# A change to a kernel

A Trainium2 kernel in raw Bass. Each change is traced through the code before it is run; then its result is given, and at the end why.

## The inputs

From the reference program:

~~~python
D_MODEL = 1024
BATCH = 1
SEQ = 1024
DEPTH = 2
N_MIXERS = 4
BLOCK = 128
CONV_K = 4
ROPE_THETA = 10000.0
EPS = 1e-6
LN_EPS = 1e-5
DEEPNORM_ALPHA = (2 * DEPTH) ** 0.25
DEEPNORM_BETA = (8 * DEPTH) ** -0.25
GDN_HEADS = 8
GDN_DK = 128
GDN_DV = 128
GDN_CHUNK = 64
GDN_QK = GDN_HEADS * GDN_DK
GDN_V = GDN_HEADS * GDN_DV
GDN_CONV = 2 * GDN_QK + GDN_V
GDN_IN = GDN_CONV + GDN_V + 2 * GDN_HEADS
SWA_HEADS = 16
SWA_KV_HEADS = 2
SWA_HD = 64
SWA_WINDOW = 128
SWA_Q = SWA_HEADS * SWA_HD
SWA_KV = SWA_KV_HEADS * SWA_HD
SWA_IN = SWA_Q + 2 * SWA_KV + SWA_Q
FOX_HEADS = 16
FOX_HD = 64
FOX_W = FOX_HEADS * FOX_HD
FOX_IN = 4 * FOX_W + FOX_HEADS
MLSTM_HEADS = 8
MLSTM_DQK = 64
MLSTM_DV = 128
MLSTM_CHUNK = 64
MLSTM_QKW = MLSTM_HEADS * MLSTM_DQK
MLSTM_V = MLSTM_HEADS * MLSTM_DV
MLSTM_IN = 2 * MLSTM_QKW + 3 * MLSTM_V + 2 * MLSTM_HEADS
kernel_name = "hybrid_interleaved_gdn_swa_fox_mlstm"
~~~

The reference program's inputs, by name, type and shape:

~~~text
x: float32 [1, 1024, 1024]
a_w_in: float32 [1, 1024, 4112]
a_conv: float32 [1, 4, 3072]
a_a_log: float32 [1, 8]
a_dt_bias: float32 [1, 8]
a_norm_g: float32 [1, 128]
a_w_out: float32 [1, 1024, 1024]
b_w_in: float32 [1, 1024, 2304]
b_sinks: float32 [1, 16]
b_w_out: float32 [1, 1024, 1024]
c_w_in: float32 [0, 1024, 4112]
c_f_bias: float32 [0, 16]
c_q_norm: float32 [0, 64]
c_k_norm: float32 [0, 64]
c_w_out: float32 [0, 1024, 1024]
d_w_in: float32 [0, 1024, 4112]
d_conv: float32 [0, 4, 1024]
d_gate_bias: float32 [0, 16]
d_norm_g: float32 [0, 128]
d_w_out: float32 [0, 1024, 1024]
ln_g: float32 [2, 1024]
ln_b: float32 [2, 1024]
~~~

## The kernel

This version passes the check below. Parts that the changes do not touch are left out, as marked.

~~~python
from contextlib import ExitStack
import numpy as np
import concourse.bass as bass
from concourse import mybir
F32 = mybir.dt.float32
F32R = mybir.dt.float32r
ALU = mybir.AluOpType
ACT = mybir.ActivationFunctionType
P = 128
SEQ = 1024
DM = 1024
NT = SEQ // P
NK = DM // P
HALF = 512
ALPHA = float(4 ** 0.25)
# ... lines 16 to 18 left out
GH = 8
CONV_K = 4
QKV_TILES = 3 * GH
TILES = QKV_TILES + GH
# ... lines 23 to 25 left out
SH = 16
HD = 64
# ... lines 28 to 30 left out
UNITS = SH // 4 * NT
WR = 10
SLICES = 3 * NK
PASSES = 3
GROUP = NK * PASSES
STEP = 3
AT_ROOTS, AT_SCALE, AT_OUT = 0.175, 0.185, 0.2
AT_TOKEN = (0.215, 0.25)
AT_MATRIX, AT_MATRIX_STEP = 0.29, 0.02
# ... lines 40 to 45 stand in the diff
    elif p < GH + 2:
        groups = list(range(QKV_GROUPS + GH * (p - GH), QKV_GROUPS + GH * (p - GH + 1)))
    else:
        groups = []
    last = 2 * TILES - 2
    events = []
    for i, g in enumerate(groups):
        t0 = GROUP * i
        for q in range(0, GROUP, STEP):
            events.append((t0 + q, 0, ("mm", g, q)))
        end = t0 + GROUP - 0.5
        events.append((end, 1, ("end", g, 0)))
        if g % 2 == 0 and g // 2 + 1 < TILES:
            events.append((t0 + 4, 1, ("weights", g // 2 + 1, 0)))
            if g // 2 + 2 < TILES:
                events.append((t0 + 16, 1, ("fetch", g // 2 + 2, 0)))
        if g % 2 == 0 and g // 2 + 1 < TILES:
            events.append((t0 + 9, 1, ("low", g // 2 + 1, 0)))
        for k in range(5 if g < QKV_GROUPS else 2):
            if g < last:
                events.append((end + 0.2 + k * 4.2, 2, ("piece", g, k)))
            elif k == 0:
                events.append((end + 0.2, 2, ("piece", g, k)))
    span = GROUP * max(len(groups), 1)
    slots = []
    if 0 <= p - 3 < GH or 0 <= p - 2 < GH:
# ... lines 72 to 77 stand in the diff
        slots += [(AT_TOKEN[i], ("T", i)) for i in range(2)]
        slots += [(AT_MATRIX + AT_MATRIX_STEP * c, ("M", c)) for c in range(NT + 1)]
    for r in (p - 3, p - 2):
        if 0 <= r < GH:
            blocks, inverse, scan, step = (AT_BLOCKS, AT_INVERSE, AT_SCAN, AT_SCAN_STEP) if r < GH - 1 else \
                                          (LAST_BLOCKS, LAST_INVERSE, LAST_SCAN, LAST_SCAN_STEP)
            items = [(blocks, ("X", 0))] + [(inverse + AT_INVERSE_STEP * i, ("L", i)) for i in range(4)]
            items += [(scan + step * (3 * c + i), ("ABC"[i], c)) for c in range(NT) for i in range(3)]
            shift = p - 2 - r
            slots += [(at - shift, (n, c, r)) for at, (n, c) in items if 0 <= at - shift < 1]
    for at, item in slots:
# ... lines 89 to 103 left out
def hybrid_trunk(nc, x, a_w_in, a_conv, a_a_log, a_dt_bias, a_norm_g, a_w_out, b_w_in, b_sinks, b_w_out,
# ... lines 105 to 107 left out
    w_out = [a_w_out[0], b_w_out[0]]
    blocks_in = nc.dram_tensor("blocks_in", [2, NT * 4, 32, 32], F32).ap()
    blocks_out = nc.dram_tensor("blocks_out", [2, NT * 4, 32, 32], F32).ap()
    ctx = ExitStack()
# ... lines 112 to 143 stand in the diff
        v_new = sbuf(st, "v_new", [P, P])
        decay = [sbuf(st, f"decay{i}", [P, P]) for i in range(2)]
        blocks = sbuf(st, "blocks", [32, 32, 32])
# ... lines 147 to 159 stand in the diff
        st.close()
        st = ExitStack()
        bT = sbuf(st, "bT", [P, NK, SEQ])
        st1 = ExitStack()
        kd = sbuf(st1, "kd", [P, 2, P + SEQ])
# ... lines 165 to 168 left out
        ws_raw = sbuf(stp, "ws_raw", [P, 2, HALF])
        ws_hi = sbuf(stp, "ws_hi", [P, WR, HALF], F32R)
        ws_lo = sbuf(stp, "ws_lo", [P, WR, HALF], F32R)
        cosr = sbuf(stp, "cosr", [P, NT, HD])
        sinr = sbuf(stp, "sinr", [P, NT, HD])
        rot = sbuf(stp, "rot", [P, 2, HALF])
        qr = sbuf(stp, "qr", [P, 2, HALF])
        stp.close()
        stz = ExitStack()
# ... lines 178 to 202 stand in the diff
        s_small = sem("s_small")
        s_xtr = sem("s_xtr")
        s_xhi = sem("s_xhi")
        s_xlo = sem("s_xlo")
# ... lines 207 to 211 left out
        s_group = sem("s_group")
# ... lines 213 to 223 left out
        s_zt = sem("s_zt")
        s_gated = sem("s_gated")
# ... lines 226 to 228 left out
        s_tr = sem("s_tr")
# ... lines 230 to 257 left out
        s_av = sem("s_av")
# ... lines 259 to 267 left out
        L = []
# ... lines 269 to 274 left out
            L[i]["wr"] = [sem(f"l{i}_wr{j}") for j in range(2)]
# ... lines 276 to 288 left out
        z_group = sem("z_group")
# ... lines 290 to 299 left out
        s_pv = sem("s_pv")
        s_ob = sem("s_ob")
        s_bg = sem("s_bg")
# ... lines 303 to 315 left out
        def _(sp):
            for t in range(NT):
                sp.dma_start(tok[:, t, :], x[0, t * P:(t + 1) * P, :]).then_inc(s_x[t], 16)
            sp.dma_start(bias2[:, 0, :], a_dt_bias[0].partition_broadcast(P)).then_inc(s_small, 16)
            sp.dma_start(bias2[:, 1, :], a_a_log[0].partition_broadcast(P)).then_inc(s_small, 16)
            sp.dma_start(norm_g[:, :], a_norm_g[0].rearrange("(p a) -> p a", a=1)).then_inc(s_small, 16)
            for i, buf in enumerate((qT[0], kT[0], qT[1])):
                sp.dma_start(buf[0:CONV_K, :], a_conv[0][:, DM * i:DM * (i + 1)]).then_inc(s_small, 16)
            for h in range(GH):
                sp.wait_ge(s_m, NT * (h + 1))
                for b in range(4):
                    sp.dma_start(blocks_in[h % 2].rearrange("(c b) j i -> b j c i", b=4)[b],
                                 nT[h % 2][32 * b:32 * b + 32, :, 32 * b:32 * b + 32]).then_inc(s_pin, 16)
                sp.wait_ge(s_pin, 64 * (h + 1))
                sp.dma_start(blocks[:, :, :], blocks_in[h % 2]).then_inc(s_pb, 16)
                sp.wait_ge(s_inv, h + 1)
                sp.dma_start(blocks_out[h % 2], blocks[:, :, :]).then_inc(s_pout, 16)
                sp.wait_ge(s_pout, 16 * (h + 1))
                if h:
                    sp.wait_ge(s_y, NT * h)
                else:
                    sp.wait_ge(s_const, 12)
                for b in range(4):
                    sp.dma_start(xT[32 * b:32 * b + 32, :, 32 * b:32 * b + 32],
# ... lines 340 to 350 stand in the diff
                sp.wait_ge(s["olo"], NK)
                sp.dma_start(lng[:, :], ln_g[i].partition_broadcast(P)).then_inc(s["params"], 16)
                sp.dma_start(lnb[:, :], ln_b[i].partition_broadcast(P)).then_inc(s["params"], 16)
                for t in range(NT):
                    if i == 0:
                        if t >= 2:
                            sp.wait_ge(s["yev"], 2 * (t - 1))
                        sp.dma_start(xres[:, t % 2, :], x[0, t * P:(t + 1) * P, :]).then_inc(s["x"][t % 2], 16)
                    else:
                        sp.wait_ge(s["ln"], t + 1)
                        sp.dma_start(out[0, t * P:(t + 1) * P, :], yr[:, t % 2, :]).then_inc(s["o"][t % 2], 16)
            out_stage(0)
            if stop == 0:
                sp.wait_ge(L[0]["ln"], NT)
                sp.dma_start(out[0].rearrange("(t p) n -> p t n", p=P), tok[:, :, :]).then_inc(s_out, 16)
                sp.wait_ge(s_out, 16)
                return
            sp.wait_ge(L[0]["xlo"], 2 * NT)
            sp.dma_start(cosr[:, :, :], rope_cos.rearrange("(t p) d -> p t d", p=P)).then_inc(q_small, 16)
            sp.dma_start(sinr[:, :, :], rope_sin.rearrange("(t p) d -> p t d", p=P)).then_inc(q_small, 16)
            sp.dma_start(sinks[:, :], b_sinks[0].partition_broadcast(P)).then_inc(q_small, 16)
            for n in range(SLICES):
                if n >= 2:
                    sp.wait_ge(q_lo, n - 1)
                bl, k = n // NK, n % NK
                c0, w = ((DM, 256), (0, HALF), (HALF, HALF))[bl]
                sp.dma_start(ws_raw[:, n % 2, 0:w], wb[k * P:(k + 1) * P, c0:c0 + w]).then_inc(q_raw[n % 2], 16)
            sp.wait_ge(q_tev, 3 * NT)
            for j in range(NK):
                if j:
                    sp.wait_ge(z_los, j)
                sp.dma_start(z_raw[:, :, :], wb_tiles[:, :, SWA_Z0 + P * j:SWA_Z0 + P * (j + 1)]).then_inc(z_rawd, 16)
            out_stage(1)
            for j in range(2):
                sp.wait_ge(L[1]["o"][j], 16 * NT // 2)
# ... lines 386 to 431 left out
        def _(pe):
            pe.wait_ge(s_const, 8)
            for t in range(NT):
                pe.wait_ge(s_x[t], 16)
                for b in range(2):
# ... lines 437 to 439 left out
                    for k in range(4):
                        mm = pe.transpose(ps[:, 4 + n % 4, k * P:(k + 1) * P],
# ... lines 442 to 444 left out
            for w in range(QKV_TILES):
                buf = (qT[0], kT[0], qT[1])[w // 8]
                mm = pe.transpose(ps[:, 2, CONV_K * w:CONV_K * (w + 1)], buf[0:CONV_K, (w % 8) * P:(w % 8 + 1) * P],
# ... lines 448 to 450 left out
            def project(g, q):
# ... lines 452 to 457 left out
                for i in range(q, q + STEP):
                    k, j = i // PASSES, i % PASSES
                    lhs = (w_hi, w_hi, w_lo)[j][w % 2]
                    rhs = (act_hi, act_lo, act_hi)[j]
                    mm = pe.matmul(ps[:, g % 2, :], lhs[:, k, :], rhs[:, k, HALF * b:HALF * (b + 1)],
# ... lines 463 to 469 left out
            for c in range(NT):
                mm = pe.transpose(ps[:, 3, 16 * c:16 * (c + 1)], gates[:, c * P:(c + 1) * P], ident[0:16, 0:16])
# ... lines 472 to 477 left out
            def token_major(h, i):
# ... lines 479 to 488 left out
                for bank, src in ((6, qT[h % 3]), (7, kT[h % 3]), (5, vT)):
                    for c in range(4):
                        mm = pe.transpose(ps[:, bank, c * P:(c + 1) * P],
                                          src[:, (4 * i + c) * P:(4 * i + c + 1) * P], ident[:, :])
                mm.then_inc(s_tr, 1)
            def scores(h, c):
# ... lines 495 to 504 left out
                cut = slice(c * P, (c + 1) * P)
# ... lines 506 to 508 left out
            def level(h, i):
# ... lines 510 to 521 left out
                for c in range(NT):
                    if i == 0:
                        for a in (0, 64):
                            b = a + 32
                            mm = pe.matmul(ps[b:b + 32, 6, 32 * c:32 * c + 32], n[a:a + 32, c, b:b + 32],
                                           xr[a:a + 32, c, 0:32], start=True, stop=True)
                    elif i == 1:
                        for a in (0, 64):
                            b = a + 32
                            mm = pe.matmul(ps[a:a + 32, 7, 32 * c:32 * c + 32], uT[b:b + 32, c, 0:32],
                                           xT[b:b + 32, c, b:b + 32], start=True, stop=True)
                        mm = pe.matmul(ps[32:64, 7, 32 * c:32 * c + 32], xT[32:64, c, 32:64], uT[32:64, c, 0:32],
                                       start=True, stop=True)
                    elif i == 2:
                        mm = pe.matmul(ps[64:128, 6, 64 * c:64 * c + 64], n[0:64, c, 64:128], xr[0:64, c, 0:64],
                                       start=True, stop=True)
                    else:
                        mm = pe.matmul(ps[0:64, 7, 64 * c:64 * c + 64], uT[64:128, c, 0:64], xT[64:128, c, 64:128],
                                       start=True, stop=True)
                mm.then_inc(s_lv, 1)
            def with_state(h, c):
                if c == 0:
                    return
                cut = slice(c * P, (c + 1) * P)
# ... lines 546 to 562 left out
            def update(h, c):
# ... lines 564 to 569 left out
                pe.matmul(ps[:, 2, P:2 * P], aT[h % 2][:, c, :], v_new[:, :], start=True, stop=True)\
                  .then_inc(s_av, 1)
            def transpose_out(h):
                pe.wait_ge(s_oscaled, h + 1)
                pe.wait_ge(s_m, NT * min(h + 2, GH))
                for b in range(2):
                    for c in range(4):
                        mm = pe.transpose(ps[:, 5 + b, c * P:(c + 1) * P], o_tok[:, 4 * b + c, :], ident[:, :])
                    mm.then_inc(s_ot, 1)
            for p, events in enumerate(PLANS):
                for kind, a, b in events:
# ... lines 581 to 588 left out
                    elif kind == "L":
                        level(b, a)
                    elif kind == "A":
                        with_state(b, a)
                    elif kind == "B":
                        solve(b, a)
                    elif kind == "C":
                        update(b, a)
            def out_stage(i):
                s = L[i]
                def turn(t):
                    pe.wait_ge(s["ln"], t + 1)
                    for b in range(2):
# ... lines 602 to 629 stand in the diff
            if stop == 0:
                return
            pe.wait_ge(L[0]["xlo"], 2 * NT)
            def project_tokens(n):
                bl, t = n // NT, n % NT
                w = (256, HALF, HALF)[bl]
                if n >= 2:
                    pe.wait_ge(q_rope, n - 1)
                for k in range(NK):
                    sl = bl * NK + k
                    if t == 0:
                        pe.wait_ge(q_lo, sl + 1)
                    for j in range(PASSES):
                        lhs = (act_hi, act_hi, act_lo)[j]
                        rhs = (ws_hi, ws_lo, ws_hi)[j]
                        mm = pe.matmul(ps[:, n % 2, 0:w], lhs[:, k, t * P:(t + 1) * P], rhs[:, sl % WR, 0:w],
                                       start=(k == 0 and j == 0), stop=(k == NK - 1 and j == PASSES - 1))
                mm.then_inc(q_group, 1)
            def turn_tokens(n):
# ... lines 649 to 651 left out
                for c in range(2 if n < NT else 4):
                    mm = pe.transpose(ps[:, 2 + n % 2, c * P:(c + 1) * P], qr[:, n % 2, c * P:(c + 1) * P], ident[:, :])
                mm.then_inc(q_tr, 1)
# ... lines 655 to 661 left out
            def logits(u):
# ... lines 663 to 665 left out
                for i in range(4):
                    r = 64 * (i % 2)
                    mm = pe.matmul(ps[:, 2 + i % 2, 256 * (i // 2):256 * (i // 2 + 1)],
                                   bT[r:r + 64, 2 * jj + i // 2, n * P:(n + 1) * P],
                                   kd[r:r + 64, jj // 2, n * P:(n + 2) * P], start=True, stop=True)
                mm.then_inc(s_s, 1)
            def project_gate(u):
# ... lines 673 to 678 left out
                for i in range(12 * (u % 2), 12 * (u % 2) + 12):
                    k, q = i // PASSES, i % PASSES
                    lhs = (z_hi, z_hi, z_lo)[q][j % 2]
                    rhs = (act_hi, act_lo, act_hi)[q]
                    mm = pe.matmul(ps[:, g % 2, :], lhs[:, k, :], rhs[:, k, HALF * b:HALF * (b + 1)],
# ... lines 684 to 686 left out
            def turn_probs(u):
                pe.wait_ge(s_norm, u + 1)
                for w, done in ((0, s_pe0), (1, s_pe1)):
                    if u >= 1:
                        pe.wait_ge(done, u)
                    for i in range(4):
                        mm = pe.transpose(ps[:, 4 + w, i * P:(i + 1) * P], logit[:, u % 2, i, w * P:(w + 1) * P],
                                          ident[:, :])
                    mm.then_inc(s_pt, 1)
            def values(u):
# ... lines 697 to 702 left out
                for e in range(2):
                    for w in range(2):
                        mm = pe.matmul(ps[64 * e:64 * e + 64, 6 + u % 2, 0:256].rearrange("p (a q) -> p a q", a=2),
# ... lines 706 to 718 left out
        def _(act):
# ... lines 720 to 759 left out
            def evacuate(g):
                b = g % 2
                act.wait_ge(s_group, g + 3)
                if g >= QKV_GROUPS:
# ... lines 764 to 767 left out
                    act.activation(th[:, :], ps[:, b, :], ACT.Tanh, scale=0.5).then_inc(s_zth, 1)
# ... lines 769 to 776 left out
                act.activation(xs[:, b, CONV_K - 1:], ps[:, b, :], ACT.Copy).then_inc(s_evac, 1)
            def gate_tanh(g):
# ... lines 779 to 781 left out
                act.activation(th[:, :], conv[:, :], ACT.Tanh).then_inc(s_th, 1)
            def token_major(h, i):
                act.wait_ge(s_tr, 2 * h + i + 1)
                if h >= 2:
                    act.wait_ge(s_av, NT * (h - 1))
# ... lines 787 to 792 left out
                act.activation(v_tok[h % 2][:, 4 * i:4 * i + 4, :],
                               ps[:, 5, :].rearrange("p (c q) -> p c q", c=4), ACT.Copy).then_inc(s_tev, 1)
                act.wait_ge(s_kd, 2 * h + i + 1)
                for q in range(4):
# ... lines 797 to 799 left out
                    act.activation(sq_junk[:, 1, :], ps[:, 7, q * P:(q + 1) * P], ACT.Square,
                                         accum_out=sc["ssk"][:, h, c:c + 1]).then_inc(s_sk, 1)
            def squares(h, c):
                act.wait_ge(s_o, NT * h + c + 1)
                if NT * h + c >= 2:
# ... lines 805 to 814 stand in the diff
                        gate_tanh(a)
                    elif kind == "weights":
                        high(a)
                    elif kind == "fetch":
                        fetch(a)
                    elif kind == "T":
                        token_major(h, a)
                    elif kind == "OF":
# ... lines 823 to 825 left out
                        if o + 1 < GH:
# ... lines 827 to 837 left out
                    elif kind == "L" and a == 0:
                        act.wait_ge(s_lv, 4 * r + 1)
                        src = ps[:, 6, 0:256].rearrange("p (c j) -> p c j", c=NT)
                        act.activation(uT[32:64, :, 0:32], src[32:64], ACT.Copy)
                        act.activation(uT[96:128, :, 0:32], src[96:128], ACT.Copy).then_inc(s_ut, 1)
                    elif kind == "L" and a == 2:
                        act.wait_ge(s_lv, 4 * r + 3)
                        act.activation(uT[64:128, :, :], ps[64:128, 6, :].rearrange("p (c j) -> p c j", c=NT),
                                       ACT.Copy).then_inc(s_ut, 1)
                    elif kind == "A" and a >= 1:
                        act.wait_ge(s_qs, 7 * r + a)
                        act.activation(q_state[:, :], ps[:, 3, 0:P], ACT.Copy, scale=sc["exp"][:, r, a:a + 1])\
                           .then_inc(s_oq, 1)
                        squares(r, a - 1)
                    elif kind == "B":
                        act.wait_ge(s_y, NT * r + a + 1)
                        act.activation(v_new[:, :], ps[:, 3, P:2 * P], ACT.Copy, scale=sc["cj"][:, r, a:a + 1])\
                           .then_inc(s_vnew, 1)
                    elif kind == "C" and a == NT - 1:
# ... lines 857 to 883 stand in the diff
                    act.activation(mv[:, t % 2, 3:4], mv[:, t % 2, 2:3], ACT.Sqrt).then_inc(s["sqrt"], 1)
                    if i == 0 and t >= 1:
                        high_x(t - 1)
# ... lines 887 to 891 left out
            act.wait_ge(L[0]["xlo"], 2 * NT)
            def high_slice(n):
                w = 256 if n < NK else HALF
                act.wait_ge(q_raw[n % 2], 16 * (n // 2 + 1))
                if n >= WR:
                    act.wait_ge(q_group, NT * ((n - WR) // NK + 1))
                act.activation(ws_hi[:, n % WR, 0:w], ws_raw[:, n % 2, 0:w], ACT.Copy).then_inc(q_hi, 1)
# ... lines 899 to 914 left out
            def high_gate(j):
                act.wait_ge(z_rawd, 16 * (j + 1))
                if j >= 2:
                    act.wait_ge(z_group, 2 * (j - 1))
                act.activation(z_hi[j % 2][:, :, :], z_raw[:, :, :], ACT.Copy).then_inc(z_his, 1)
            high_gate(0)
            for u in range(UNITS + 2):
# ... lines 922 to 927 left out
                if 1 <= u <= UNITS:
                    v = u - 1
                    act.wait_ge(s_pt, 2 * v + 1)
                    if v >= 2:
                        act.wait_ge(s_pv, v - 1)
                    act.activation(prob[:, v % 2, 0], ps[:, 4, :].rearrange("p (i q) -> p i q", i=4), ACT.Copy)\
                       .then_inc(s_pe0, 1)
                if u < UNITS and u % 2:
                    g = u // 2
                    act.wait_ge(z_group, g + 1)
                    if g:
                        act.wait_ge(z_t, g)
# ... lines 940 to 945 stand in the diff
            own = Link(dve, s_dve)
            def low(w):
                dve.wait_ge(s_whi, w + 2)
                dve.tensor_tensor(w_lo[w % 2][:, :, :], w_raw[:, :, :], w_hi[w % 2][:, :, :].bitcast(F32),
                                  ALU.subtract).then_inc(s_wlo, 1)
            low(-1)
            for n in range(2 * NT):
                dve.wait_ge(s_xhi, n + 1)
                t, b = n // 2, n % 2
                cut = (slice(None), slice(4 * b, 4 * b + 4), slice(t * P, (t + 1) * P))
                dve.tensor_tensor(act_lo[cut], ps[:, 4 + n % 4, :].rearrange("p (k q) -> p k q", k=4),
                                  act_hi[cut].bitcast(F32), ALU.subtract).then_inc(s_xlo, 1)
# ... lines 958 to 966 left out
            dve.tensor_scalar(gt[:, 0], lg[:, 0:GH, :], -1.0, 80.0, ALU.mult, ALU.min).then_inc(s_gd, 1)
# ... lines 968 to 985 left out
            dve.tensor_tensor(gt[:, 1], gt[:, 0], sc["gc"][:, :, :], ALU.subtract).then_inc(s_gd, 1)
# ... lines 987 to 989 left out
            def piece(g, k):
# ... lines 991 to 1024 left out
                else:
                    dve.wait_ge(s_th, g + 1)
                    kind = w % 3
                    if kind == 2:
                        if h >= 1:
                            dve.wait_ge(s_tr, 2 * h)
# ... lines 1031 to 1049 left out
            def exponents(h, c):
# ... lines 1051 to 1053 left out
                dve.scalar_tensor_tensor(decay[c % 2][:, :], ps[:, 7, 0:P], sc["gc"][:, h, c:c + 1], causal[:, :],
                                         ALU.subtract, ALU.min).then_inc(s_dp, 1)
            def matrices(h, c):
                dve.wait_ge(s_dt, NT * h + c + 1)
                dve.wait_ge(s_kk, NT * h + c + 1)
                bank = 5 + c % 2
                if c == 0:
                    own.wait()
                own.next(dve.scalar_tensor_tensor(nT[h % 2][:, c, :], ps[:, bank, 0:P], sc["ncj"][:, h, c:c + 1],
# ... lines 1063 to 1072 stand in the diff
                        low(a)
                    elif kind == "OF":
                        if o >= 0:
                            dve.wait_ge(s_sso, NT * (o + 1))
                            dve.scalar_tensor_tensor(sc["sso"][:, o, :], sc["sso"][:, o, :], 1.0 / P,
                                                     sc["aq"][:, o, :], ALU.mult, ALU.add).then_inc(s_of, 1)
                    elif kind == "T":
                        dve.wait_ge(s_tr, 2 * h + a + 1)
                        if h >= 2:
                            dve.wait_ge(s_av, NT * (h - 1))
                        dve.tensor_tensor(k_dec[h % 2][:, 4 * a:4 * a + 4, :],
# ... lines 1084 to 1114 left out
                    elif kind == "L" and a == 1:
                        dve.wait_ge(s_lv, 4 * r + 2)
                        src = ps[:, 7, 0:256].rearrange("p (c j) -> p c j", c=NT)
                        dve.tensor_copy(xT[0:32, :, 32:64], src[0:32])
                        dve.tensor_copy(xT[64:96, :, 96:128], src[64:96])
                        dve.tensor_copy(xr[32:64, :, 0:32], src[32:64]).then_inc(s_xl, 1)
# ... lines 1121 to 1124 left out
                    elif kind == "A" and a >= 1:
# ... lines 1126 to 1128 left out
                        dve.scalar_tensor_tensor(resid[:, :], ps[:, 2, 0:P], sc["nexp"][:, r, a:a + 1],
                                                 v_tok[r % 2][:, a, :], ALU.mult, ALU.add).then_inc(s_resid, 1)
                    elif kind == "C":
# ... lines 1132 to 1139 left out
                        dve.wait_ge(s_av, NT * r + a + 1)
                        if a == 0:
                            dve.tensor_copy(o_tok[:, 0, :], ps[:, 2, P:2 * P]).then_inc(s_o, 1)
                        else:
                            dve.wait_ge(s_oq, 7 * r + a)
                            dve.tensor_tensor(o_tok[:, a, :], ps[:, 2, P:2 * P], q_state[:, :], ALU.add)\
# ... lines 1146 to 1166 stand in the diff
                    q = t % 2
                    dve.wait_ge(s["y"], t + 1)
                    if i == 0:
                        dve.wait_ge(s["x"][q], 16 * (t // 2 + 1))
                    elif t >= 2:
                        dve.wait_ge(s["o"][q], 16 * (t // 2))
                    if t:
                        dve.wait_ge(s["ln"], t)
# ... lines 1175 to 1181 stand in the diff
                        own.next(dve.bn_stats(stats[:, q, half, :], yr[:, q, HALF * half:HALF * (half + 1)]))
                    own.wait()
                    own.next(dve.bn_aggr(mv[:, q, 0:2], stats[:, q, :, :].rearrange("p a b -> p (a b)")))
                    own.wait()
                    dve.tensor_scalar(mv[:, q, 2:3], mv[:, q, 1:2], LN_EPS, None, ALU.add).then_inc(s["st"], 1)
# ... lines 1187 to 1189 left out
                    own.next(dve.tensor_scalar(yr[:, q, :], yr[:, q, :], mv[:, q, 0:1], mv[:, q, 3:4],
                                               ALU.subtract, ALU.mult))
                    own.wait()
                    own.next(dve.tensor_tensor(yr[:, q, :], yr[:, q, :], lng[:, :], ALU.mult))
                    own.wait()
                    dst = tok[:, t, :] if i == 0 else yr[:, q, :]
                    dve.tensor_tensor(dst, yr[:, q, :], lnb[:, :], ALU.add).then_inc(s["ln"], 1)
# ... lines 1197 to 1204 left out
            def low_slice(n):
                w = 256 if n < NK else HALF
                dve.wait_ge(q_hi, n + 1)
                dve.tensor_tensor(ws_lo[:, n % WR, 0:w], ws_raw[:, n % 2, 0:w], ws_hi[:, n % WR, 0:w].bitcast(F32),
                                  ALU.subtract).then_inc(q_lo, 1)
# ... lines 1210 to 1212 left out
            for n in range(3 * NT):
# ... lines 1214 to 1222 left out
                src = ps[:, n % 2, 0:w].rearrange("p (h d) -> p h d", h=heads)
# ... lines 1224 to 1249 left out
            for u in range(UNITS + 2):
                if u < UNITS:
# ... lines 1252 to 1269 left out
                    dve.tensor_tensor(sm["off"][:, q, :], sinks[:, 4 * jj:4 * jj + 4], sm["max"][:, q, :],
                                      ALU.subtract).then_inc(s_neg, 1)
                if 1 <= u <= UNITS:
# ... lines 1273 to 1275 left out
                    if v >= 2:
                        dve.wait_ge(s_pv, v - 1)
# ... lines 1278 to 1294 left out
                if u >= 2:
                    v = u - 2
                    jj, n = v // NT, v % NT
                    dve.wait_ge(s_pv, v + 1)
                    dve.tensor_copy(bT[:, 2 * jj:2 * jj + 2, n * P:(n + 1) * P],
                                    ps[:, 6 + v % 2, 0:256].rearrange("p (a q) -> p a q", a=2)).then_inc(s_ob, 1)
                    if n == NT - 1:
                        dve.wait_ge(s_ob, v + 1)
                        dve.wait_ge(z_t, 4 * (jj + 1))
                        for i in range(2):
                            dve.scalar_tensor_tensor(bT[:, 2 * jj + i, :], zg[:, i, :], 0.5, bT[:, 2 * jj + i, :],
                                                     ALU.mult, ALU.mult).then_inc(s_bg, 1)
                if u < UNITS and u % 2:
                    g = u // 2
                    j, b = g // 2, g % 2
                    dve.wait_ge(z_th, g + 1)
                    if j >= 2:
                        dve.wait_ge(s_bg, 2 * (j // 2))
                    dve.scalar_tensor_tensor(zg[:, j % 2, HALF * b:HALF * (b + 1)], zt[:, :], 1.0, ps[:, g % 2, :],
# ... lines 1314 to 1319 stand in the diff
def rope_tables():
    half = HD // 2
    inv = np.float32(10000.0) ** (-np.arange(half, dtype=np.float32) / np.float32(half))
    ang = np.arange(SEQ, dtype=np.float32)[:, None] * inv[None, :]
    cos, sin = np.cos(ang), np.sin(ang)
    return (np.concatenate([cos, cos], axis=1).astype(np.float32),
            np.concatenate([-sin, sin], axis=1).astype(np.float32))
def kernel(**inputs):
# ... lines 1328 to 1331 left out
    named = [(n, np.ascontiguousarray(inputs[n])) for n in _INS] + [("rope_cos", cos), ("rope_sin", sin)]
# ... lines 1333 to 1340 left out
~~~

## The check

Each version is built for the chip and then run in the instruction-level simulator with its race detector on. The run must end, and the outputs must be finite and agree with the reference within bounds. A version can fail by a data race, a semaphore race, a deadlock, NaN or inf, wrong values, a read of memory that it has not written, or a refusal by the build. The simulator fills memory that was never written with NaN and refuses most reads of bytes that still belong to an earlier tile.

## Change 1, to the kernel above

~~~diff
--- before.py
+++ after.py
@@ -40,6 +40,8 @@
 AT_BLOCKS, AT_INVERSE, AT_INVERSE_STEP = 0.4, 0.465, 0.02
 AT_SCAN, AT_SCAN_STEP = 0.54, 0.026
 LAST_BLOCKS, LAST_INVERSE, LAST_SCAN, LAST_SCAN_STEP = 0.21, 0.23, 0.32, 0.028
+OUT_BANKS = (0, 2, 4, 0, 2, 0, 2, 0)
+EARLY = (3, 6)
 def plan(p):
     if p < GH:
         groups = list(range(6 * p, 6 * p + 6))
@@ -72,6 +74,8 @@
         slots += [(AT_ROOTS, ("OF", 0))]
     if 0 <= p - 3 < GH:
         slots += [(AT_SCALE, ("OS", 0)), (AT_OUT, ("OT", 0))]
+    if p == GH + 2:
+        slots += [(0.1 + 0.2 * k, ("W", k)) for k in range(EARLY[0])]
     if 0 <= p - 2 < GH:
         slots += [(AT_SCALE, ("VS", 0))]
     if 0 <= p - 1 < GH:
@@ -112,32 +116,40 @@
     with ctx:
         def sem(name):
             return ctx.enter_context(nc.semaphore(name))
+        taken = [0]
         def sbuf(stack, name, shape, dt=F32):
+            taken[0] += -(-4 * int(np.prod(shape[1:])) // 32) * 32
             return stack.enter_context(nc.sbuf_tensor(name, shape, dt))
         ps = ctx.enter_context(nc.psum_tensor("ps", [P, 8, HALF], F32))
         act_hi = sbuf(ctx, "act_hi", [P, NK, SEQ], F32R)
         act_lo = sbuf(ctx, "act_lo", [P, NK, SEQ], F32R)
         tok = sbuf(ctx, "tok", [P, NT, SEQ])
         ident = sbuf(ctx, "ident", [P, P])
+        taken[0] = 0
         st = ExitStack()
-        qT = [sbuf(st, f"qT{i}", [P, SEQ]) for i in range(3)]
-        kT = [sbuf(st, f"kT{i}", [P, SEQ]) for i in range(3)]
-        vT = sbuf(st, "vT", [P, SEQ])
-        k_dec = [sbuf(st, f"k_dec{i}", [P, NT, P]) for i in range(2)]
-        v_tok = [sbuf(st, f"v_tok{i}", [P, NT, P]) for i in range(2)]
-        aT = [sbuf(st, f"aT{i}", [P, NT, P]) for i in range(2)]
-        nT = [sbuf(st, f"nT{i}", [P, NT, P]) for i in range(2)]
+        qT, kT, k_dec, v_tok, aT, nT = [None] * 3, [None] * 3, [None] * 2, [None] * 2, [None] * 2, [None] * 2
+        def head_buffers(odd, spare):
+            for i in (1,) if odd else (0, 2):
+                qT[i] = sbuf(st, f"qT{i}", [P, SEQ])
+                kT[i] = sbuf(st, f"kT{i}", [P, SEQ])
+            nT[odd] = sbuf(st, f"nT{odd}", [P, NT, P])
+            if not spare:
+                late_buffers(odd)
+        def late_buffers(odd):
+            k_dec[odd] = sbuf(st, f"k_dec{odd}", [P, NT, P])
+            v_tok[odd] = sbuf(st, f"v_tok{odd}", [P, NT, P])
+            aT[odd] = sbuf(st, f"aT{odd}", [P, NT, P])
+        head_buffers(1, False)
         xT = sbuf(st, "xT", [P, NT, P])
         o_tok = sbuf(st, "o_tok", [P, NT, P])
         o_flat = o_tok[:, :, :].rearrange("p a b -> p (a b)")
         xr = o_flat[:, 0:NT * 64].rearrange("p (c j) -> p c j", c=NT)
         uT = o_flat[:, NT * 64:NT * 128].rearrange("p (c j) -> p c j", c=NT)
+        head_buffers(0, True)
         w_raw = sbuf(st, "w_raw", [P, NK, P])
         w_hi = [sbuf(st, f"w_hi{i}", [P, NK, P], F32R) for i in range(2)]
         w_lo = [sbuf(st, f"w_lo{i}", [P, NK, P], F32R) for i in range(2)]
-        xs = sbuf(st, "xs", [P, 2, HALF + CONV_K - 1])
         conv = sbuf(st, "conv", [P, HALF])
-        th = sbuf(st, "th", [P, HALF])
         state = sbuf(st, "state", [P, P])
         resid = sbuf(st, "resid", [P, P])
         q_state = sbuf(st, "q_state", [P, P])
@@ -147,13 +159,18 @@
         rank1 = sbuf(st, "rank1", [32, 256])
         tri = sbuf(st, "tri", [P, P])
         causal = sbuf(st, "causal", [P, P])
+        bias2 = sbuf(st, "bias2", [P, 2, GH])
+        convw = sbuf(st, "convw", [P, CONV_K, QKV_TILES])
+        sq_junk = sbuf(st, "sq_junk", [P, 2, P])
+        sso_junk = sbuf(st, "sso_junk", [P, 2, P])
         sc = {n: sbuf(st, "sc_" + n, [P, GH, NT]) for n in
               ("beta", "g", "gc", "exp", "nexp", "kdec", "elast", "ssk", "ssq", "cj", "ncj", "rk", "aq", "sso")}
-        bias2 = sbuf(st, "bias2", [P, 2, GH])
-        convw = sbuf(st, "convw", [P, CONV_K, QKV_TILES])
         norm_g = sbuf(st, "norm_g", [P, 1])
-        sq_junk = sbuf(st, "sq_junk", [P, 2, P])
-        sso_junk = sbuf(st, "sso_junk", [P, 2, P])
+        xs = sbuf(st, "xs", [P, 2, HALF + CONV_K - 1])
+        th = sbuf(st, "th", [P, HALF])
+        spare_at = taken[0]
+        vT = sbuf(st, "vT", [P, SEQ])
+        late_buffers(0)
         gates = vT[0:16, :]
         conv_rows = qT[0][0:CONV_K, :]
         gt = conv[:, :].rearrange("p (a h c) -> p a h c", a=8, h=GH)
@@ -178,25 +195,32 @@
         z_raw = sbuf(stz, "z_raw", [P, NK, P])
         z_hi = [sbuf(stz, f"z_hi{i}", [P, NK, P], F32R) for i in range(2)]
         z_lo = [sbuf(stz, f"z_lo{i}", [P, NK, P], F32R) for i in range(2)]
-        zg = sbuf(stz, "zg", [P, 2, SEQ])
         zt = sbuf(stz, "zt", [P, HALF])
         logit = sbuf(stz, "logit", [P, 2, 4, 2 * P])
         prob = sbuf(stz, "prob", [P, 2, 2, 4, P])
         sm = {n: sbuf(stz, "sm_" + n, [P, 2, 4]) for n in ("max", "neg", "sum", "off", "sink", "den", "rden")}
+        zg = sbuf(stz, "zg", [P, 2, SEQ])
         stz.close()
         st1.close()
         st.close()
+        taken[0] = 0
         st = ExitStack()
         lng = sbuf(st, "lng", [P, DM])
         lnb = sbuf(st, "lnb", [P, DM])
         xres = sbuf(st, "xres", [P, 2, DM])
         yr = sbuf(st, "yr", [P, 2, DM])
-        fill = sbuf(st, "fill", [P, 2 * DM])
         stats = sbuf(st, "stats", [P, 2, 2, 6])
         mv = sbuf(st, "mv", [P, 2, 4])
+        fill = sbuf(st, "fill", [P, (4 * NK * DM - taken[0]) // 4])
+        wo_hi, wo_lo = [None] * NK, [None] * NK
+        for k in range(1, NK):
+            wo_hi[k] = sbuf(st, f"wo_hi{k}", [P, DM], F32R)
+        for k in range(1, NK):
+            wo_lo[k] = sbuf(st, f"wo_lo{k}", [P, DM], F32R)
+        gap = sbuf(st, "gap", [P, (spare_at - taken[0]) // 4])
         wo_raw = sbuf(st, "wo_raw", [P, 2, DM])
-        wo_hi = sbuf(st, "wo_hi", [P, NK, DM], F32R)
-        wo_lo = sbuf(st, "wo_lo", [P, NK, DM], F32R)
+        wo_hi[0] = sbuf(st, "wo_hi0", [P, DM], F32R)
+        wo_lo[0] = sbuf(st, "wo_lo0", [P, DM], F32R)
         st.close()
         s_const = sem("s_const")
         s_x = [sem(f"s_x{t}") for t in range(NT)]
@@ -340,11 +364,10 @@
                                  blocks_out[h % 2].rearrange("(c b) j i -> b j c i", b=4)[b]).then_inc(s_xt, 16)
             def out_stage(i):
                 s = L[i]
-                if i == 0:
-                    sp.wait_ge(s_gated, 2 * GH)
-                else:
-                    sp.wait_ge(s_bg, NK)
                 for k in range(NK):
+                    if i == 0 and k < 2:
+                        sp.wait_ge(s_tr, 2 * GH)
+                        sp.wait_ge(s_av, NT * (GH - 1))
                     if k >= 2:
                         sp.wait_ge(s["wolo"], k - 1)
                     sp.dma_start(wo_raw[:, k % 2, :], w_out[i][k * P:(k + 1) * P, :]).then_inc(s["wr"][k % 2], 16)
@@ -602,28 +625,36 @@
                         n = 2 * t + b
                         if n >= 4:
                             pe.wait_ge(s["xlo"], n - 3)
+                        elif n >= 2:
+                            pe.wait_ge(s["yev"], 6)
                         for k in range(4):
-                            mm = pe.transpose(ps[:, 4 + n % 4, k * P:(k + 1) * P],
+                            mm = pe.transpose(ps[:, 4 + (n + 2) % 4, k * P:(k + 1) * P],
                                               tok[:, t, (4 * b + k) * P:(4 * b + k + 1) * P], ident[:, :])
                         mm.then_inc(s["xtr"], 1)
-                for t in range(NT):
-                    if t >= 2:
-                        pe.wait_ge(s["yev"], 2 * (t - 1))
-                    cut = slice(t * P, (t + 1) * P)
+                before = (None, None, None, 0, 1, 3, 4, 5)
+                def step(t, k):
+                    for half in range(2):
+                        for j in range(PASSES):
+                            lhs = (act_hi, act_hi, act_lo)[j]
+                            rhs = (wo_hi, wo_lo, wo_hi)[j][k]
+                            mm = pe.matmul(ps[:, OUT_BANKS[t] + half, :], lhs[:, k, t * P:(t + 1) * P],
+                                           rhs[:, HALF * half:HALF * (half + 1)],
+                                           start=(k == 0 and j == 0), stop=(k == NK - 1 and j == PASSES - 1))
+                    if k == NK - 1:
+                        mm.then_inc(s["y"], 1)
+                for k in range(NK):
+                    pe.wait_ge(s["olo"], k + 1)
+                    pe.wait_ge(s["wolo"], k + 1)
+                    step(0, k)
+                    step(1, k)
+                for t in range(2, NT):
+                    if before[t] is not None:
+                        pe.wait_ge(s["yev"], 2 * (before[t] + 1))
                     for k in range(NK):
-                        if t == 0:
-                            pe.wait_ge(s["olo"], k + 1)
-                            pe.wait_ge(s["wolo"], k + 1)
-                        for half in range(2):
-                            for j in range(PASSES):
-                                lhs = (act_hi, act_hi, act_lo)[j]
-                                rhs = (wo_hi, wo_lo, wo_hi)[j]
-                                mm = pe.matmul(ps[:, 2 * (t % 2) + half, :], lhs[:, k, cut],
-                                               rhs[:, k, HALF * half:HALF * (half + 1)],
-                                               start=(k == 0 and j == 0), stop=(k == NK - 1 and j == PASSES - 1))
-                    mm.then_inc(s["y"], 1)
-                    if i == 0 and t >= 1:
-                        turn(t - 1)
+                        step(t, k)
+                    if i == 0:
+                        for u in ((0,), (1,), (2, 3), (4,), (5,), (6,))[t - 2]:
+                            turn(u)
                 if i == 0:
                     turn(NT - 1)
             out_stage(0)
@@ -805,10 +836,28 @@
                     act.wait_ge(s_sso, NT * h + c - 1)
                 act.activation(sso_junk[:, c % 2, :], o_tok[:, c, :], ACT.Square, accum_out=sc["sso"][:, h, c:c + 1])\
                    .then_inc(s_sso, 1)
+            def high_out(i, k):
+                if i == 0:
+                    act.wait_ge(s_group, 2 * TILES + 2)
+                    act.wait_ge(s_gated, 2 * (k + 1))
+                else:
+                    act.wait_ge(z_group, 2 * NK)
+                    act.wait_ge(s_bg, k + 1)
+                act.activation(act_hi[:, k, :], (tok, bT)[i][:, k, :], ACT.Copy).then_inc(L[i]["ohi"], 1)
+            def high_wo(i, k):
+                act.wait_ge(L[i]["wr"][k % 2], 16 * (k // 2 + 1))
+                if k == 1 and i == 0:
+                    act.wait_ge(s_av, NT * GH)
+                elif k == 1:
+                    act.wait_ge(s_pv, UNITS)
+                act.activation(wo_hi[k][:, :], wo_raw[:, k % 2, :], ACT.Copy).then_inc(L[i]["wohi"], 1)
             for p, events in enumerate(PLANS):
                 h, o = p - 1, p - 3
                 for kind, a, b in events:
                     r = b
+                    if kind == "W":
+                        high_out(0, a)
+                        high_wo(0, a)
                     if kind == "end":
                         evacuate(a)
                     elif kind == "piece" and a < QKV_GROUPS and b == 3:
@@ -857,27 +906,17 @@
                         squares(r, a)
             def out_stage(i):
                 s = L[i]
-                src = (tok, bT)[i]
-                if i == 0:
-                    act.wait_ge(s_group, 2 * TILES + 2)
-                else:
-                    act.wait_ge(z_group, 2 * NK)
                 for k in range(NK):
-                    if i == 0:
-                        act.wait_ge(s_gated, 2 * (k + 1))
-                    else:
-                        act.wait_ge(s_bg, k + 1)
-                    act.activation(act_hi[:, k, :], src[:, k, :], ACT.Copy).then_inc(s["ohi"], 1)
-                    if k == 0:
-                        act.wait_ge((s_gated, s_bg)[i], (2 * GH, NK)[i])
-                    act.wait_ge(s["wr"][k % 2], 16 * (k // 2 + 1))
-                    act.activation(wo_hi[:, k, :], wo_raw[:, k % 2, :], ACT.Copy).then_inc(s["wohi"], 1)
+                    if k >= EARLY[i]:
+                        high_out(i, k)
+                    if k >= (EARLY[0], 1)[i]:
+                        high_wo(i, k)
                 def high_x(t):
                     for b in range(2):
                         n = 2 * t + b
                         act.wait_ge(s["xtr"], n + 1)
                         act.activation(act_hi[:, 4 * b:4 * b + 4, t * P:(t + 1) * P],
-                                       ps[:, 4 + n % 4, :].rearrange("p (k q) -> p k q", k=4), ACT.Copy)\
+                                       ps[:, 4 + (n + 2) % 4, :].rearrange("p (k q) -> p k q", k=4), ACT.Copy)\
                            .then_inc(s["xhi"], 1)
                 for t in range(NT):
                     act.wait_ge(s["st"], t + 1)
@@ -940,6 +979,11 @@
                     act.activation(zt[:, :], ps[:, g % 2, :], ACT.Tanh, scale=0.5).then_inc(z_th, 1)
                 if u % 4 == 1 and u // 4 + 1 < NK:
                     high_gate(u // 4 + 1)
+                if u == UNITS - 1:
+                    high_wo(1, 0)
+                elif u >= UNITS:
+                    for k in range(3 * (u - UNITS), 3 * (u - UNITS) + 3):
+                        high_out(1, k)
             out_stage(1)
         @block.vector
         def _(dve):
@@ -1063,10 +1107,23 @@
                                                   decay[c % 2][:, :], ALU.mult, ALU.mult))
                 dve.tensor_tensor(aT[h % 2][:, c, :], ps[:, bank, P:2 * P], decay[c % 2][:, :], ALU.mult)\
                    .then_inc(s_m, 1)
+            def low_out(i, k):
+                dve.wait_ge(L[i]["ohi"], k + 1)
+                dve.tensor_tensor(act_lo[:, k, :], (tok, bT)[i][:, k, :], act_hi[:, k, :].bitcast(F32), ALU.subtract)\
+                   .then_inc(L[i]["olo"], 1)
+            def low_wo(i, k):
+                dve.wait_ge(L[i]["wohi"], k + 1)
+                if k == NK - 1:
+                    dve.wait_ge((s_gated, s_bg)[i], (2 * GH, NK)[i])
+                dve.tensor_tensor(wo_lo[k][:, :], wo_raw[:, k % 2, :], wo_hi[k][:, :].bitcast(F32), ALU.subtract)\
+                   .then_inc(L[i]["wolo"], 1)
             for p, events in enumerate(PLANS):
                 h, o = p - 1, p - 3
                 for kind, a, b in events:
                     r = b
+                    if kind == "W":
+                        low_out(0, a)
+                        low_wo(0, a)
                     if kind == "piece":
                         piece(a, b)
                     elif kind == "low":
@@ -1146,21 +1203,18 @@
                                .then_inc(s_o, 1)
             def out_stage(i):
                 s = L[i]
-                src = (tok, bT)[i]
                 own = Link(dve, s["dve"])
                 for k in range(NK):
-                    dve.wait_ge(s["ohi"], k + 1)
-                    dve.tensor_tensor(act_lo[:, k, :], src[:, k, :], act_hi[:, k, :].bitcast(F32), ALU.subtract)\
-                       .then_inc(s["olo"], 1)
-                    dve.wait_ge(s["wohi"], k + 1)
-                    dve.tensor_tensor(wo_lo[:, k, :], wo_raw[:, k % 2, :], wo_hi[:, k, :].bitcast(F32),
-                                      ALU.subtract).then_inc(s["wolo"], 1)
+                    if k >= EARLY[i]:
+                        low_out(i, k)
+                    if k >= (EARLY[0], 1)[i]:
+                        low_wo(i, k)
                 def low_x(t):
                     for b in range(2):
                         n = 2 * t + b
                         dve.wait_ge(s["xhi"], n + 1)
                         cut = (slice(None), slice(4 * b, 4 * b + 4), slice(t * P, (t + 1) * P))
-                        dve.tensor_tensor(act_lo[cut], ps[:, 4 + n % 4, :].rearrange("p (k q) -> p k q", k=4),
+                        dve.tensor_tensor(act_lo[cut], ps[:, 4 + (n + 2) % 4, :].rearrange("p (k q) -> p k q", k=4),
                                           act_hi[cut].bitcast(F32), ALU.subtract).then_inc(s["xlo"], 1)
                 dve.wait_ge(s["params"], 32)
                 for t in range(NT):
@@ -1175,7 +1229,7 @@
                     x_old = xres[:, q, :] if i == 0 else tok[:, t, :]
                     for half in range(2):
                         cut = slice(HALF * half, HALF * (half + 1))
-                        dve.scalar_tensor_tensor(yr[:, q, cut], x_old[:, cut], ALPHA, ps[:, 2 * q + half, :],
+                        dve.scalar_tensor_tensor(yr[:, q, cut], x_old[:, cut], ALPHA, ps[:, OUT_BANKS[t] + half, :],
                                                  ALU.mult, ALU.add).then_inc(s["yev"], 1)
                     for half in range(2):
                         dve.wait_ge(s["yev"], 2 * t + half + 1)
@@ -1314,6 +1368,11 @@
                                              ALU.add, ALU.mult).then_inc(z_t, 1)
                 if u % 4 == 1 and u // 4 + 1 < NK:
                     low_gate(u // 4 + 1)
+                if u == UNITS - 1:
+                    low_wo(1, 0)
+                elif u >= UNITS:
+                    for k in range(3 * (u - UNITS), 3 * (u - UNITS) + 3):
+                        low_out(1, k)
             out_stage(1)
 _INS = ["x", "a_w_in", "a_conv", "a_a_log", "a_dt_bias", "a_norm_g", "a_w_out", "b_w_in", "b_sinks", "b_w_out",
         "ln_g", "ln_b"]
~~~

### Trace

1. Hunks in order.
 - New `OUT_BANKS` and `EARLY`; plan p = 10 gains ("W", 0..2) at 0.1, 0.3, 0.5.
 - `taken` counts bytes. The head buffers are reordered, `xs`/`th` move late, and `vT`, `k_dec0`, `v_tok0`, `aT0` go last.
 - `zg` moves to the end of `stz`.
 - `wo_hi`/`wo_lo` become per-k tensors around `fill` and `gap`.
 - SP replaces the `s_gated`/`s_bg` wait by `s_tr`/`s_av` for stage 0 and by nothing for stage 1.
 - PE interleaves tiles 0 and 1, uses banks 0 to 5 for output, and rotates the turn banks by two.
 - ACT and DVE get `high_out`/`high_wo` and `low_out`/`low_wo`, called early, and DVE reads the new banks.

2. First-phase bytes from `st`. `qT1,kT1,nT1,k_dec1,v_tok1,aT1` end at 24576, `xT` at 28672, `o_tok` at 32768. `qT0,kT0,qT2,kT2,nT0` end at 53248, `w_raw` 57344, `w_hi` 65536, `w_lo` 73728, `conv` 75776. State, resid and q_state end at 77312, `v_new` 77824, `decay` 78848, `blocks` 82944, `rank1/tri/causal` 84992. `bias2/convw` end at 85440, the junk buffers at 87488, `sc` 91072, `norm_g` 91104, `xs` 95232, `th` 97280 = `spare_at`. Then `vT` to 101376, `k_dec0` 105472, `v_tok0` 109568, `aT0` 113664. With 98816 bytes below, the total is 212480, under about 212,800. The printed set only changes order.

3. Output-stage bytes. `lng,lnb,xres,yr` take 24576 and `stats,mv` 128, so `fill` is 2016 floats, ending at 32768. `wo_hi1..7` end at 61440 and `wo_lo1..7` at 90112. `gap` is 7168 bytes, positive. `wo_raw` covers `vT` and `k_dec0`, `wo_hi0` covers `v_tok0`, and `wo_lo0` covers `aT0`. `o_tok`, `xs`, `th`, `norm_g` and the sc rows `rk,aq,sso` lie in unwritten holes.

4. Can the early `wo_raw` DMA hit live data? `vT` is last read by head 7's transposes, and `s_tr` reaches 2*8 = 16 there. `k_dec0` serves head 6; `s_av >= 56` covers heads 0 to 6. The printed end of `update` is the `aT` matmul with `s_av`, and the Trainium skill's TensorE page says matmuls complete in program order. ACT and DVE writes to `v_tok0` and `aT0` follow through `wr` and `wohi`. Whether the gate pieces (lines 991 to 1024) use `vT` as scratch is not printed.

5. W events. Head 7's scan ends at 0.32 + 0.028*23 = 0.964 in p = 9, so `s_av` 64 is reachable before p = 10. W0 waits `s_group` 66, the last value `evacuate(63)` uses, then `s_gated` 2. W1 needs `s_av >= 64`; its `wo_hi1` covers `qT0`, used by head 6, and `wo_lo1` covers `w_hi1`, closed by `s_group`. W2 writes over `kT0` and `w_lo0`. Heads 0 to 2 were gated in p = 8, as g = 48..55 are heads 0 to 3. Only head 7 is still in flight, in `o_tok`, and it is untouched.

6. Later overlays in stage 0. `wo_hi6` over `w_raw`: its last reader `low` precedes the last projection. `wo_lo4` over conv/state/resid/q_state/v_new is written after DVE's wait for `s_sso` 64, which covers DVE's own accesses to them; PE and ACT readers precede `s_av` 64. `wo_lo5/6` cover `blocks`, whose DMA out is followed by `s_pout`, the reload and head 7's solve. `wo_lo7` covers the front of `sc` and waits for `s_gated` 16. `lng`, `lnb`, `xres` follow `olo` 8, hence `ohi` 8 and gated 16. Each closes.

7. Stage-0 PSUM. PE reaches `step(0,0)` after its own `transpose_out(7)` into banks 5 and 6, which waits `s_oscaled` 8. Banks 0/1 held groups 62/63; their pieces at 167.7 and 191.7 of 192 precede W0 on strict-FIFO DVE, and PE needs `olo >= 1`. Banks 2/3 were drained through head 7's output. Tile 2 uses 4/5 only after `step(*,7)` waited `olo` 8, so ACT's copies out of 5/6 are done.

8. Bank reuse with `before`: t=3 banks 0/1 waits `yev` 2 (t=0). t=4 banks 2/3 waits 4 (t=1). t=5 waits 8 (t=3), t=6 waits 10 (t=4), t=7 waits 12 (t=5). All match. DVE reads `OUT_BANKS[t]+half`. Tiles 0 and 1 increment `y` to 1, then 2, each group in its own banks.

9. Turns: n=0,1 use banks 6/7; n=2,3 use 4/5 behind `yev >= 6`, exactly tile 2's reads; n=4 uses 6 behind `xlo >= 1`. ACT and DVE use the same `(n + 2) % 4`. Can the order lock? `turn(0)` after tile 2 needs `ln` 1. ACT at t=1 posts sqrt before `high_x(0)`. `turn(1)` needs `ln` 2 and `yev` 6; DVE gets tile 2's `y` without it. `turn(3)` needs `ln` 4 and `xlo` 4. The exact DVE place of `low_x` is left out; with it after `ln` as on ACT's `t - 1`, `low_x(1)` gives 4 at t=2 and `ln` 4 precedes `low_x(2)`. `turn(7)` needs `ln` 8 and `xlo` 12 from `low_x(5)` at t=6. No cycle. Act columns t are rewritten only after `y` t+1.

10. Stage 1 SP issues `wo_raw` at 97280 with no new wait. It has passed `q_tev` 24, so `qr` and `rot`, which may lie there, are finished. Does `zg` reach 97280? `kd` ends at 41984; lines 165 to 168 are left out. The `stz` set sums to 47328, so those lines may hold up to 7968 bytes; a values buffer of about 4608, sinks and a mask stay below it. The exact sum cannot be formed. Stage 0's own readers of `wo_raw` are closed through `xlo` 16.

11. Stage 1 early calls. u=31: `high_wo(1,0)` and `low_wo(1,0)` write above 105472. u=32: k=0..2, u=33: k=3..5; `s_bg` is 6 from u=25, `z_group` 16 from u=31. k=6,7 come in `out_stage`, after bg 8 at DVE's u=33. `wo_hi1` onward waits `s_pv` 32, so `kd`, values, logit and prob are free. `wo_lo7`, under `zg`, waits bg 8. Banks 0/1: zg's read at u=31 precedes `olo` 1. Banks 4/5 were evacuated before `values(31)`. Banks 6/7 are untouched.

12. Counts: `ohi`, `wohi`, `olo`, `wolo` are each raised once per k, in ascending k, with `wr` per parity. No second source meets a wait. The new ACT/DVE operands are SBUF fp32 or fp32r as before.

13. The riskiest new access is the DMA into `wo_raw` over `vT`/`k_dec0`, closed by `s_tr` 16 and `s_av` 56; in stage 1 it rests on the byte layout. No printed line leads to a failure. The remaining doubt is the unprinted scratch use and sizes. The forecast is a pass.

Verdict before the run: it passes the check (chance of passing: 82 in 100).

### Result

The version passed the check.

## Why change 1 passed

A near version failed with a data race:

~~~text
RaceCondition: Single-core race (core 0)
WRITE(wo_raw) without proper synchronization with prior op READ(th) which is DVE instruction #808, but this WRITE is only synchronized with DVE instructions through #807. The current op is SDMA packets on HWDGE queue of SP (qSPDynamicHW) engines 0,1,2,3,4,5,6,7,8,9,10,11,12,13,14,15 (#94 on engine 0).
[cut]
~~~

From that version to this one:

~~~diff
--- before.py
+++ after.py
@@ -41,4 +41,5 @@
 AT_SCAN, AT_SCAN_STEP = 0.54, 0.026
 LAST_BLOCKS, LAST_INVERSE, LAST_SCAN, LAST_SCAN_STEP = 0.21, 0.23, 0.32, 0.028
+OUT_BANKS = (0, 2, 4, 0, 2, 0, 2, 0)
 EARLY = (3, 6)
 def plan(p):
@@ -118,5 +119,5 @@
         taken = [0]
         def sbuf(stack, name, shape, dt=F32):
-            taken[0] += 4 * int(np.prod(shape[1:]))
+            taken[0] += -(-4 * int(np.prod(shape[1:])) // 32) * 32
             return stack.enter_context(nc.sbuf_tensor(name, shape, dt))
         ps = ctx.enter_context(nc.psum_tensor("ps", [P, 8, HALF], F32))
@@ -631,5 +632,4 @@
                                               tok[:, t, (4 * b + k) * P:(4 * b + k + 1) * P], ident[:, :])
                         mm.then_inc(s["xtr"], 1)
-                banks = (0, 2, 4, 0, 2, 0, 2, 0)
                 before = (None, None, None, 0, 1, 3, 4, 5)
                 def step(t, k):
@@ -638,5 +638,5 @@
                             lhs = (act_hi, act_hi, act_lo)[j]
                             rhs = (wo_hi, wo_lo, wo_hi)[j][k]
-                            mm = pe.matmul(ps[:, banks[t] + half, :], lhs[:, k, t * P:(t + 1) * P],
+                            mm = pe.matmul(ps[:, OUT_BANKS[t] + half, :], lhs[:, k, t * P:(t + 1) * P],
                                            rhs[:, HALF * half:HALF * (half + 1)],
                                            start=(k == 0 and j == 0), stop=(k == NK - 1 and j == PASSES - 1))
@@ -1230,5 +1230,5 @@
                     for half in range(2):
                         cut = slice(HALF * half, HALF * (half + 1))
-                        dve.scalar_tensor_tensor(yr[:, q, cut], x_old[:, cut], ALPHA, ps[:, 2 * q + half, :],
+                        dve.scalar_tensor_tensor(yr[:, q, cut], x_old[:, cut], ALPHA, ps[:, OUT_BANKS[t] + half, :],
                                                  ALU.mult, ALU.add).then_inc(s["yev"], 1)
                     for half in range(2):
~~~

The tightest place is the border between `th` and `wo_raw`. SP starts the `wo_raw` DMA after only `s_tr` 16 and `s_av` 56. Neither orders DVE's last reads of `th`, so disjoint addresses must protect them.

The line is `taken[0] += -(-4 * int(np.prod(shape[1:])) // 32) * 32`. With it `spare_at` is 97280, `gap` is 7168 bytes, and `wo_raw` begins exactly where `th` ends.

The near version added unrounded bytes. `norm_g` counted 4 instead of 32 and `xs` 4120 instead of 4128, so `spare_at` was 36 short, 97244. `gap` became 7132 bytes, which a 32-byte slot rounds to 7136. `wo_raw` then began at 97248, 32 bytes inside `th`. The message names this pair, `WRITE(wo_raw)` against `READ(th)`, with DVE ordered only through #807 and the read being #808. The rule is the code's own layout plus the detector's demand for an ordering wherever a DMA's write overlaps bytes that an engine has read. The 32-byte slot follows from the corrected line and fits the message.

The near version had a second mismatch. PE wrote tile 2 to banks 4 and 5 while DVE read `2 * q + half`, banks 0 and 1. The race came first, so that fault's own result is not run. The passing version uses `OUT_BANKS[t] + half` on both engines.

On a chip. No chip run of this version is shown, and a pass in the simulator leaves that open.

The trace in hindsight. The forecast was right. Steps 2 and 3 decide it: the padded sums give 97280 and a gap of 7168 bytes, which keep `xs` and `th` clear of `wo_raw`. Step 8 closes the bank choice on both engines. The trace used the 32-byte padding in its sums without naming it as the point on which the border depends, and step 13 credited the two waits for `vT` and `k_dec0` only. Step 4 rested on the unprinted pieces, step 9 on the unprinted place of `low_x`, and step 10 on guessed sizes for left-out buffers; the pass settles these for the checker.

To carry over. When a buffer is placed by a running byte count so that it clears live data that no wait protects, recount both layouts with the allocator's slot rounding. When output banks become a table, check that the writing and the reading engine both index it.
